# A change to a kernel

A Trainium2 kernel in Tile. Each change is traced through the code before it is run; then its result is given, and at the end why.

## The inputs

From the reference program:

~~~python
D_MODEL = 1024
BATCH = 1
SEQ = 256
DEPTH = 2
N_MIXERS = 2
N_MLA_LAYERS = (DEPTH + 1) // 2
N_SB_LAYERS = DEPTH // 2
BLOCK_Q = 128
EPS = 1e-6
MLA_HEADS = 8
MLA_Q_LORA = 384
MLA_KV_LORA = 256
MLA_NOPE = 128
MLA_ROPE = 64
MLA_V = 128
ROPE_THETA = 10000.0
POS_OFFSET_MAX = 4096
SB_HEADS = 8
SB_HEAD_DIM = D_MODEL // SB_HEADS
MEM_LEN = 256
MEM_HEADS = 4
MEM_HEAD_DIM = 128
D_FF = 4 * D_MODEL
NEG_BIG = -1e30
N_A_LAYERS = DEPTH // 2
N_B_LAYERS = DEPTH - N_A_LAYERS
ALPHA = (2.0 * DEPTH) ** 0.25
BETA = (8.0 * DEPTH) ** -0.25
LN_EPS = 1e-5
NEG_INF = -1e30
RET_HEADS = 4
RET_QK_DIM = D_MODEL // RET_HEADS
RET_V_DIM = 2 * D_MODEL // RET_HEADS
RET_CHUNK = 128
RET_IN = 2 * RET_HEADS * RET_QK_DIM + 2 * RET_HEADS * RET_V_DIM
NSA_HEADS = 16
NSA_GROUPS = 4
NSA_REP = NSA_HEADS // NSA_GROUPS
NSA_HEAD_DIM = D_MODEL // NSA_HEADS
N_BRANCH = 3
CMP_STRIDE = 16
CMP_LEN = 2 * CMP_STRIDE
CMP_HIDDEN = 256
SLC_BLOCK = 64
SLC_TOPK = 16
WINDOW = 512
Q_BLOCK = 128
def setup_inputs(seed=0):
    out = dict(first_inputs(seed))
    for name, value in second_inputs(seed + 1).items():
        if name != "x":
            out[name + "_2"] = value
    return out
def setup_inputs(seed=0):
    import zlib
    import numpy as np
    out = dict(_drawn_inputs(seed))
    spreads = {}
    factors = {'norm_mix': 3.725,
     'norm_cross': 8.0,
     'norm_mem': 7.554,
     'mla_g_q': 8.0,
     'mla_g_kv': 5.909,
     'ada_b_2': 3.32,
     'kv_ada_b_2': 29.213,
     'cmp_pe_2': 8.0,
     'cmp_b1_2': 62.566}
    for name, (base, spread) in spreads.items():
        noise = np.random.default_rng([zlib.crc32(name.encode()), seed]).standard_normal(out[name].shape)
        drawn = base * np.exp(spread * noise) if base else spread * noise
        out[name] = jnp.asarray(drawn.astype(out[name].dtype))
    for name, factor in factors.items():
        out[name] = (out[name] * factor).astype(out[name].dtype)
    return out
~~~

## The kernel

This version passes the check below. Parts that the changes do not touch are left out, as marked.

~~~python
import math
from contextlib import ExitStack
import numpy as np
import concourse.bass as bass
from concourse import mybir
F32 = mybir.dt.float32
F32R = mybir.dt.float32r
F16 = mybir.dt.float16
I32 = mybir.dt.int32
U32 = mybir.dt.uint32
AF = mybir.ActivationFunctionType
ALU = mybir.AluOpType
AX = mybir.AxisListType
PSUM = bass.MemoryType.PSUM
P = 128
S = 256
D = 1024
KT = D // P
EPS = 1e-6
# ... lines 20 to 22 left out
TWO_PI = 2.0 * math.pi
H_MLA, QL, KVL, ROPE = 8, 384, 256, 64
# ... lines 25 to 27 left out
PART = 64
GROUP = 4
EARLY = 32
W_SCALE = 1024.0
RAW_BUFS = 4
CONV_BUFS = 4
AHEAD = 4
# ... lines 35 to 49 left out
def _pack_t(w, cols=None, group=0):
    if cols is None:
        cols = [slice(i * P, (i + 1) * P) for i in range(w.shape[1] // P)]
    t = _tiles(w, cols)
    if group:
        k = w.shape[0] // P
        head = t[:group * k].reshape(group, k, P, P).transpose(1, 0, 2, 3).reshape(group * k, P, P)
        t = np.concatenate([head, t[group * k:]], axis=0)
    return _grans(t)
# ... lines 59 to 64 left out
def _consts():
# ... lines 66 to 80 left out
    cols, arrs, at = {}, [], 0
    for n, a in parts.items():
        cols[n] = (at, at + a.shape[1])
        at += a.shape[1]
        arrs.append(np.asarray(a, dtype=f))
# ... lines 86 to 102 left out
        dec.append(np.concatenate(full, axis=1))
# ... lines 104 to 112 left out
def _vectors(a):
# ... lines 114 to 123 left out
    at = 0
# ... lines 125 to 128 left out
def pack(a):
# ... lines 130 to 141 left out
    o["mla_dkv"] = _pack_t(w, [slice(i * P, (i + 1) * P) for i in range(5)] + [rope_cols], group=GROUP)
    uq, ukv = a["mla_w_uq"][0], a["mla_w_ukv"][0]
    blocks = []
    for h in range(H_MLA):
        b = h * (P + ROPE)
        r = b + P
        blocks.append(_tiles(uq, [slice(b, b + P),
                                  np.concatenate([np.arange(r, r + ROPE), np.arange(r + half, r + ROPE),
                                                  np.arange(r, r + half)])]))
        blocks.append(_tiles(ukv, [slice(h * 2 * P, h * 2 * P + P)]))
    o["mla_heads"] = _grans(np.concatenate(blocks, axis=0))
    vcols = np.concatenate([np.arange(h * 2 * P + P, (h + 1) * 2 * P) for h in range(H_MLA)])
    o["mla_v"] = _pack_v(ukv[:, vcols])
    o["mla_o"] = _pack_t(a["mla_w_o"][0])
# ... lines 156 to 167 stand in the diff
    o["ret_v"] = _pack_v(wr[:, 2 * D:4 * D])
    o["ret_qk"] = _pack_t(wr, [slice(s * D + h * 256 + j * P, s * D + h * 256 + (j + 1) * P)
                               for h in range(RET_H) for s in range(2) for j in range(2)])
    o["ret_g"] = _pack_t(wr[:, 4 * D:])
    o["ret_o"] = _pack_t(a["ret_w_o_2"][0])
    kv = a["nsa_w_kv_2"]
    order = [0, 128, 256, 384, 512, 640, 1024, 1152]
    o["nsa_k"] = _pack_t(kv, [slice(c, c + P) for c in order], group=GROUP)
# ... lines 176 to 179 left out
    o["nsa_q"] = _pack_t(wi, pairs)
    gate = np.concatenate([wi[:, D:], np.zeros((D, P - 48), wi.dtype)], axis=1)
    o["nsa_gate"] = _pack_t(gate)
    o["nsa_o"] = _pack_t(a["nsa_w_o_2"][0][np.concatenate(pairs)])
# ... lines 184 to 188 left out
    for i in range(2):
        o[f"peer_q{i}"] = _pack_t(a["peer_w_q_2"][i], group=GROUP)
# ... lines 191 to 198 left out
class Stream:
    def __init__(self, k, plan):
        self.k = k
        self.grans = [g for _, gs in plan for g in gs]
# ... lines 203 to 208 stand in the diff
        self.col = 0
    def start(self):
        while self.next_dma < min(RAW_BUFS, len(self.grans)):
            self._dma()
            self.k.early_load(self.next_dma - 1)
    def _dma(self):
        g = self.next_dma
        raw = self.k.stream.tile([P, 1024], F32, name="raw", bufs=RAW_BUFS)
        self.k.nc.sync.dma_start(raw, self.grans[g])
        self.raw[g] = raw
        self.next_dma += 1
    def _conv(self):
        g = self.next_conv
        k = self.k
        raw = self.raw.pop(g)
        h = k.stream.tile([P, 1024], F32R, name="wh", bufs=CONV_BUFS)
# ... lines 225 to 238 stand in the diff
        if self.col == 0:
# ... lines 240 to 245 stand in the diff
        self.col += cols
        if self.col == 1024:
            self.col = 0
            self.at += 1
        return h[:, c:c + cols], l[:, c:c + cols]
    def skip(self):
        if self.col:
            self.col = 0
            self.at += 1
class TileSum:
    def __init__(self, k, ps, n, start=True):
        self.k, self.ps, self.n, self.start = k, ps, n, start
    def square(self, i, src):
        sq = self.k.act.tile([P, S], F32, name="sq", bufs=2)
        self.k.nc.scalar.activation(sq, src, AF.Square)
        self.add(i, sq)
    def add(self, i, x):
# ... lines 263 to 266 left out
        elif i < self.n - 1:
# ... lines 268 to 270 left out
            k.nc.gpsimd.tensor_tensor(self.acc, prev, x, op=ALU.add)
# ... lines 272 to 275 left out
            k.later(lambda: mm(self.ps, k.ones, x, start=False, stop=True, skip_group_check=True))
class Kern:
# ... lines 278 to 283 stand in the diff
        for g in list(self.bg):
            try:
# ... lines 286 to 288 left out
    def drain_bg(self):
        while self.bg:
# ... lines 291 to 296 stand in the diff
        for d in self.defer:
            d[0] -= 1
        run = [d for d in self.defer if d[0] <= 0][:cap]
        self.defer = [d for d in self.defer if d not in run]
        return [f for _, f in run]
    def flush(self):
        d, self.defer = self.defer, []
        for _, f in d:
            f()
# ... lines 306 to 308 left out
    def v(self, name, i):
        a, b = VEC[name]
        assert a + i < b
        return self.vec[:, a + i:a + i + 1]
    def mm3(self, ps, wh, wl, xh, xl, start, stop):
        mm = self.nc.tensor.matmul
# ... lines 315 to 331 stand in the diff
                kw = dict(skip_group_check=True)
                mm(o, wh, xh[:, i, :], start=i == 0 and n % 2 == 0, stop=False, **kw)
                mm(o, wh, xl[:, i, :], start=False, stop=False, **kw)
                mm(o, wl, xh[:, i, :], start=False, stop=i == kt - 1, **kw)
        self.flush()
# ... lines 337 to 342 stand in the diff
            for i in range(kt):
                wh, wl = self.ws.block(name, P)
                self.mm3(ps, wh, wl, xh[:, i, :], xl[:, i, :], i == 0, i == kt - 1)
            for f in d:
                f()
# ... lines 348 to 353 stand in the diff
                ps = self.ps.tile([P, 512], F32, name="lin")
                pt.append(ps)
            d = self.due()
            for i in range(kt):
                wh, wl = self.ws.block(name, 512)
                for b in range(2):
                    t = slice(b * P, (b + 1) * P)
                    mm(pt[b], xh[:, i, t], wh, start=i == 0, stop=False)
                    mm(pt[b], xl[:, i, t], wh, start=False, stop=False)
                    mm(pt[b], xh[:, i, t], wl, start=False, stop=i == kt - 1)
            for f in d:
                f()
# ... lines 366 to 377 stand in the diff
        nc.vector.tensor_scalar(v, ps, 1.0 / n, eps, op0=ALU.mult, op1=ALU.add)
        return self.rstd_of(v, pool, name, width, out)
    def rstd_of(self, v, pool, name, width=S, out=None):
        nc = self.nc
        y = pool.tile([P, width], F32, name="modt", bufs=2)
        t = pool.tile([P, width], F32, name="modt", bufs=2)
        r = (out or pool).tile([P, width], F32, name=name)
        nc.scalar.activation(y, v, AF.Ln)
        nc.scalar.activation(y, y, AF.Exp, scale=-0.5)
        nc.vector.scalar_tensor_tensor(t, y, -0.5, v, op0=ALU.mult, op1=ALU.mult)
        nc.vector.tensor_mul(t, t, y)
        nc.vector.scalar_tensor_tensor(r, t, 1.5, y, op0=ALU.add, op1=ALU.mult)
        return r
    def setup(self):
# ... lines 392 to 394 left out
        self.stream = ctx.enter_context(tc.tile_pool(name="stream", bufs=1))
        self.xp = ctx.enter_context(tc.tile_pool(name="xres", bufs=1))
        arr, self.ccols = _consts()
# ... lines 398 to 404 stand in the diff
        nc.vector.memset(self.ones, 1.0)
# ... lines 406 to 416 stand in the diff
        nc, cp = self.nc, self.cp
        self.iota8 = cp.tile([P, P, 8], F16, name="iota8")
        nc.vector.tensor_copy(self.iota8, self.c("iota").unsqueeze(2).to_broadcast([P, P, 8]))
    def open_ps(self):
        es = ExitStack()
# ... lines 422 to 427 stand in the diff
    def rope_table(self):
# ... lines 429 to 431 left out
        t = tp.tile([P, S], F32, name="meanc", bufs=1)
# ... lines 433 to 435 left out
        nc.vector.tensor_scalar(t, ang, 1.0 / TWO_PI, pht, op0=ALU.mult, op1=ALU.add)
        nc.vector.tensor_scalar(t, t, 12582912.0, None, op0=ALU.add)
        nc.vector.tensor_scalar(t, t, -12582912.0, None, op0=ALU.add)
        c1 = 6.28125
        rest = TWO_PI - c1
        c2 = float(np.float32(round(rest * 2 ** 21) / 2 ** 21))
        c3 = rest - c2
# ... lines 443 to 452 left out
        nc.scalar.activation(e, self.crow, AF.Exp, scale=-1.0)
        nc.scalar.activation(e, e, AF.Ln, bias=1.0)
        nc.scalar.activation(e, e, AF.Exp, scale=-1.0)
        nc.vector.tensor_tensor(self.crow, self.crow, e, op=ALU.mult)
    def ada_gen(self):
# ... lines 458 to 461 left out
        tiles = {}
# ... lines 463 to 475 left out
        nc.vector.tensor_tensor(self.mod, self.mod, self.vec[:, a:b], op=ALU.add)
        for c0 in (8, 32, 48 + 8, 48 + 32, 96 + 8):
            nc.vector.tensor_scalar(self.mod[:, c0:c0 + 8], self.mod[:, c0:c0 + 8], 1.0, None, op0=ALU.add)
    def norm_begin(self, gname, gi, kts=KT, tag="x", pool=None, bank="sum"):
        st = {}
# ... lines 481 to 483 left out
        st["ps"] = self.ps.tile([P, S], F32, name=bank, bufs={"sum": 1, "o": 1, "s": 2}[bank])
# ... lines 485 to 487 left out
    def norm_tile(self, st, n, src):
        st["sum"].square(n, src)
        self.split(st["h"][:, n, :], st["l"][:, n, :], src, self.v(st["g"], st["gi"] + n))
# ... lines 491 to 497 stand in the diff
            if scale is None:
                nc.vector.tensor_tensor(x, ps, x, op=ALU.add)
            else:
                t = self.act.tile([P, S], F32, name="modt", bufs=2)
                nc.vector.tensor_tensor(t, ps, scale, op=ALU.mult)
# ... lines 503 to 509 stand in the diff
            if "r" not in box:
# ... lines 511 to 517 stand in the diff
        sm = pool.tile([P, 2], F32, name="sm", bufs=5)
        cm = self.c("cmask")
        for i, sl in enumerate((slice(0, P), slice(P, 384))):
            nc.vector.tensor_tensor_reduce(out=s[:, sl], in0=ps[:, sl], in1=cm[:, sl], scale=1.0, scalar=-3e38,
                                           op0=ALU.add, op1=ALU.max, accum_out=mx[:, i:i + 1])
        nc.vector.tensor_scalar(mx, mx, -scale, None, op0=ALU.mult)
# ... lines 524 to 529 stand in the diff
            nc.vector.tensor_tensor(sm, sm, gate, op=ALU.mult)
        for i, sl in enumerate((slice(0, P), slice(P, 384))):
            nc.vector.tensor_scalar(s[:, sl], s[:, sl], sm[:, i:i + 1], None, op0=ALU.mult)
        return s
    def transp(self, s, n, pool, name="pT", tb=2):
        nc = self.nc
        pt = self.ps.tile([P, 512], F32, name="t", bufs=1)
        for i in range(n):
            nc.tensor.transpose(pt[:, i * P:(i + 1) * P], s[:, i * P:(i + 1) * P], self.ident)
        r = pool.tile([P, n * P], F32, name=name, bufs=tb)
        nc.scalar.copy(r, pt[:, :n * P])
        return r
    def pv(self, pT, v0, v1):
        mm = self.nc.tensor.matmul
        o = self.ps.tile([P, S], F32, name="o", bufs=1)
        mm(o, v0, pT[:, 0:256], start=True, stop=False)
        mm(o[:, P:], v1, pT[:, 256:384], start=False, stop=True)
        return o
    class Pipe:
        def __init__(self, steps, lag):
            self.steps, self.lag, self.q = steps, list(lag) + [0], []
        def push(self, h):
            self.q.append([h, 0, None, 0])
            self.run()
        def run(self):
            for e in list(self.q):
                e[3] -= 1
                if e[3] > 0:
                    continue
                e[2] = self.steps[e[1]](e[0], e[2])
                e[3] = self.lag[e[1]]
                e[1] += 1
                if e[1] == len(self.steps):
                    self.q.remove(e)
# ... lines 564 to 569 stand in the diff
                yield
    def mla(self):
        nc, tc, ps = self.nc, self.tc, self.ps
        self.mem_load()
        st = self.norm_begin("norm_mix", 0, bank="s")
        rs = self.late(st, D, "rs")
        with tc.tile_pool(name="mla", bufs=1, reuse_waits="tile") as mp:
            cq = self.norm_begin("g_q", 0, 3, "cq", mp)
            ckv = self.norm_begin("g_kv", 0, 2, "ckv", mp, bank="o")
# ... lines 579 to 583 left out
            rr = {}
            def evac(n, p):
                if n < 3:
# ... lines 587 to 604 stand in the diff
                    nc.vector.tensor_tensor(kpe, kpe, r, op=ALU.mult)
            def pre(i):
                self.norm_tile(st, i, self.X[:, i, :])
                if i == KT - 1:
                    self.rope_table()
                    self.logexp()
            self.lin_head("mla_dkv", st["h"], st["l"], KT, evac, self.ps, "lin", pre=pre)
            self.lin_t("mla_dkv", st["h"], st["l"], KT, 6, evac, first=GROUP)
            def evac_v(g, b, p):
                if g == 0 and b == 0:
                    pk = self.ps.tile([P, S], F32, name="o", bufs=1)
# ... lines 616 to 621 stand in the diff
            self.bg.append(self.ada_gen())
            rq = rr["q"]
            self.lin_v("mla_v", ckv["h"], ckv["l"], 2, 2, evac_v)
            scale = (P + ROPE) ** -0.5
            oh = mp.tile([P, KT, S], F32R, name="oh")
            ol = mp.tile([P, KT, S], F32R, name="ol")
            mm = nc.tensor.matmul
            def scores(h, qk):
                qn, qp, kn = qk
                p = self.ps.tile([P, 512], F32, name="s", bufs=2)
                for qs, sl, ks in ((slice(0, P), slice(0, P), slice(0, P)), (slice(P, S), slice(P, 384), slice(0, S))):
                    mm(p[:, sl], qn[:, qs], kn[:, ks], start=True, stop=False)
                    mm(p[:, sl], qp[:, qs], krot[:, ks], start=False, stop=True)
                return self.soft_causal(p, scale, mp)
            def tr(h, s):
                return self.transp(s, 3, mp)
            def out(h, pT):
# ... lines 639 to 645 stand in the diff
                    t = mp.tile([P, S], F32, name=f"qk{j}", bufs=2)
                    dst.append(t)
                def evac_q(n, p):
                    nc.vector.tensor_tensor(dst[n], p, (rq, rqcs)[n], op=ALU.mult)
                def evac_k(n, p):
                    nc.vector.tensor_tensor(dst[2], p, rr["k"], op=ALU.mult)
                self.lin_t("mla_heads", cq["h"], cq["l"], 3, 2, evac_q)
                self.lin_t("mla_heads", ckv["h"], ckv["l"], 2, 1, evac_k)
                self.later(lambda h=h, dst=dst: pipe.push((h, dst)), 2)
            self.flush()
            self.bg.append(pipe.gen())
            self.mem_v(0)
            pipe.drain()
            self.nxt = self.norm_begin("norm_cross", 0)
            self.resid("mla_o", oh, ol, KT, self.nxt)
# ... lines 661 to 663 left out
    def mem_k(self, i, hook=None):
        nc = self.nc
        mp = self.mempool
# ... lines 667 to 674 left out
        def pre(n):
            if i == 0:
                self.norm_tile(st, n, self.memn[:, n, :])
                if hook:
                    hook(n)
            else:
                self.split(st["h"][:, n, :], st["l"][:, n, :], self.memn[:, n, :], self.v("norm_mem", i * KT + n))
        def evac_k(n, p):
            nc.scalar.copy(mk[:, n, :], p)
        self.lin_head(f"xa_k{i}", st["h"], st["l"], KT, evac_k, self.ps, "lin", pre=pre)
        if self.mem_r is None:
            self.mem_r = self.norm_finish(st, D, "memr", self.mempool)
            self.mem_col = self.mempool.tile([P, 2], F32, name="memcol")
        for n in range(4):
            nc.gpsimd.tensor_tensor(mk[:, n, :], mk[:, n, :], self.mem_r, op=ALU.mult)
    def cols(self, r, dst):
# ... lines 691 to 704 stand in the diff
        st = self.nxt
        rs = self.late(st, D, "rs")
        mm = nc.tensor.matmul
        scale = P ** -0.5
        with tc.tile_pool(name="cross", bufs=1, reuse_waits="tile") as mp:
            oh = mp.tile([P, 4, S], F32R, name="coh")
            ol = mp.tile([P, 4, S], F32R, name="col")
            def scores(h, q):
                p = self.ps.tile([P, 512], F32, name="s", bufs=2)
                for b in range(2):
                    mm(p[:, b * S:(b + 1) * S], q[:, b * P:(b + 1) * P], self.mk[i][:, h, :], start=True, stop=True)
                mx = mp.tile([P, 2], F32, name="mx", bufs=5)
                sm = mp.tile([P, 2], F32, name="sm", bufs=5)
                s = mp.tile([P, 2, S], F32, name="ss", bufs=3)
                nc.vector.tensor_reduce(mx, p.rearrange("p (b k) -> p b k", b=2), axis=AX.X, op=ALU.max)
                nc.vector.tensor_scalar(mx, mx, -scale, None, op0=ALU.mult)
# ... lines 721 to 726 stand in the diff
                return s
            def tr(h, s):
                pt = self.ps.tile([P, 512], F32, name="t", bufs=1)
                for m in range(2):
                    for b in range(2):
                        nc.tensor.transpose(pt[:, m * S + b * P:m * S + (b + 1) * P],
                                            s[:, b, m * P:(m + 1) * P], self.ident)
                r = mp.tile([P, 512], F32, name="pT", bufs=2)
                nc.scalar.copy(r, pt)
                return r
            def out(h, pT):
                o = self.ps.tile([P, S], F32, name="o", bufs=1)
# ... lines 739 to 745 stand in the diff
                self.later(lambda: pipe.push((n, q)))
            self.lin_t(f"xa_q{i}", st["h"], st["l"], KT, 4, evac)
            self.flush()
            if i == 0:
# ... lines 750 to 758 stand in the diff
        rs = self.late(st, D, "rs")
        with tc.tile_pool(name="mlp", bufs=1, reuse_waits="tile") as mp:
            yh = mp.tile([P, 32, S], F32R, name="yh")
            yl = mp.tile([P, 32, S], F32R, name="yl")
            def evac(n, p):
# ... lines 764 to 768 left out
                nc.vector.tensor_tensor(yl[:, n, :], y, yh[:, n, :].bitcast(F32), op=ALU.subtract)
                if n == 1:
                    rs()
            self.lin_t(f"mlp_in{i}", st["h"], st["l"], KT, 32, evac)
            r2 = mp.tile([P, S], F32, name="r2")
# ... lines 774 to 779 left out
    def sb(self):
        nc, tc = self.nc, self.tc
        st = self.nxt
        rs = self.late(st, D, "rs")
        mm = nc.tensor.matmul
        scale = P ** -0.5
        with tc.tile_pool(name="sb", bufs=1, reuse_waits="tile") as mp:
# ... lines 787 to 795 left out
            oh = mp.tile([P, KT, S], F32R, name="oh")
            ol = mp.tile([P, KT, S], F32R, name="ol")
            def scores(h, qk):
                q, k = qk
                p = self.ps.tile([P, 512], F32, name="s", bufs=2)
                mm(p[:, 0:256], k[:, 0:P], q, start=True, stop=True)
                mm(p[:, 256:384], k[:, P:], q[:, P:], start=True, stop=True)
                z = mp.tile([P, 384], F32, name="z", bufs=4)
                e = mp.tile([P, 384], F32, name="e", bufs=2)
                sp = mp.tile([P, 384], F32, name="sp", bufs=3)
                nc.scalar.activation(z, p[:, :384], AF.Copy, scale=scale)
                nc.scalar.activation(e, p[:, :384], AF.Abs, scale=scale)
                nc.scalar.activation(e, e, AF.Exp, scale=-1.0)
                nc.scalar.activation(e, e, AF.Ln, bias=1.0)
                nc.vector.scalar_tensor_tensor(sp, z, 0.0, e, op0=ALU.max, op1=ALU.add)
                for c0 in (0, 256):
                    nc.gpsimd.affine_select(sp[:, c0:c0 + P], sp[:, c0:c0 + P], pattern=[[1, P]],
                                            compare_op=ALU.is_gt, fill=0.0, base=0, channel_multiplier=-1)
                return z, sp
            def sums(h, zs):
                z, sp = zs
                p = self.ps.tile([P, 512], F32, name="t", bufs=1)
                tril = self.c("tril")
# ... lines 819 to 824 stand in the diff
                                            compare_op=ALU.is_gt, fill=NEG, base=0, channel_multiplier=-1)
                nc.scalar.activation(z, z, AF.Exp)
                return z
            def out(h, a):
# ... lines 829 to 835 stand in the diff
                    t = mp.tile([P, S], F32, name=f"qk{j}", bufs=2)
                    dst.append(t)
                def evac(n, p):
                    nc.vector.tensor_tensor(dst[n], p, box["r"], op=ALU.mult)
# ... lines 840 to 848 stand in the diff
        t = self.act.tile([P, S], F32, name="modt", bufs=2)
        (eng or self.nc.vector).tensor_scalar(t, src, self.modcol(sc, n), self.modcol(sh, n), op0=ALU.mult, op1=ALU.add)
        self.split(h, l, t)
    def final(self):
        nc = self.nc
        st = self.nxt
        r = self.norm_finish(st, D, "rs")
        self.h1 = self.act.tile([P, KT, S], F32R, name="xh", bufs=1), self.act.tile([P, KT, S], F32R, name="xl", bufs=1)
# ... lines 857 to 865 left out
    def ret(self):
        nc, tc = self.nc, self.tc
        mm = nc.tensor.matmul
        xh, xl = self.h1
        with tc.tile_pool(name="ret", bufs=1, reuse_waits="tile") as mp:
# ... lines 871 to 874 left out
            on = mp.tile([P, 16, S], F32, name="on")
# ... lines 876 to 884 left out
            def scores(h, qk):
                q, k = qk
                p = self.ps.tile([P, 512], F32, name="s", bufs=2)
                for j in range(2):
                    mm(p[:, 0:256], k[:, j, 0:P], q[:, j, :], start=j == 0, stop=j == 1)
                for j in range(2):
                    mm(p[:, 256:384], k[:, j, P:], q[:, j, P:], start=j == 0, stop=j == 1)
                a = mp.tile([P, 384], F32, name="a", bufs=2)
                nc.vector.tensor_tensor(a, p[:, :384], tab[:, 512 + h * 384:512 + (h + 1) * 384], op=ALU.mult)
                return a
            def out(h, a):
                pss = self.ps.tile([P, S], F32, name="sum", bufs=1)
                for d in range(4):
                    c = slice(h * 512 + d * P, h * 512 + (d + 1) * P)
                    o = self.pv(a, V[:, 0, c], V[:, 1, c])
                    sq = self.act.tile([P, S], F32, name="sq", bufs=2)
                    nc.scalar.activation(sq, o, AF.Square)
                    nc.vector.tensor_copy(on[:, h * 4 + d, :], o)
                    mm(pss, self.ones, sq, start=d == 0, stop=d == 3)
                return pss
            def norm(h, pss):
                r = self.rstd(pss, RET_DV, LN_EPS, self.act, "rs")
                for d in range(4):
                    o = on[:, h * 4 + d, :]
                    nc.vector.tensor_tensor(o, o, r, op=ALU.mult)
            pipe = self.Pipe([lambda h, _: scores(*h), lambda h, s: out(h[0], s), lambda h, t: norm(h[0], t)], (1, 1))
            for h in range(RET_H):
                raw = mp.tile([P, 4, S], F32, name="qkr", bufs=1)
                q = mp.tile([P, 2, S], F32, name="q", bufs=2)
                k = mp.tile([P, 2, S], F32, name="k", bufs=2)
                def evac(n, p):
# ... lines 916 to 918 left out
                    dst = (q, k)[n // 2]
# ... lines 920 to 939 left out
            pipe.drain()
# ... lines 941 to 971 left out
        m2 = self.act.tile([P, S], F32, name="meanc", bufs=1)
# ... lines 973 to 980 left out
        ps = self.ps.tile([P, 2, S], F32, name="sum", bufs=1)
# ... lines 982 to 1010 left out
    def peer(self, layer):
# ... lines 1012 to 1014 left out
        hh = self.act.tile([P, KT, S], F32R, name="xh", bufs=1)
        hl = self.act.tile([P, KT, S], F32R, name="xl", bufs=1)
# ... lines 1017 to 1029 left out
        pw = es.enter_context(tc.tile_pool(name="pw", bufs=2, space=PSUM, reuse_waits="tile"))
        iota = self.c("iota")
        tk = ExitStack()
        tp = tk.enter_context(tc.tile_pool(name="topk", bufs=1, reuse_waits="tile"))
# ... lines 1034 to 1075 left out
        def route():
            done = 0
# ... lines 1078 to 1087 left out
            for b in range(2):
                s2 = sv[b].rearrange("p (h c) k -> p h c k", c=2)
# ... lines 1090 to 1122 left out
            sm = tile2([P, 8], F32, "wsum")
# ... lines 1124 to 1135 left out
            pt = []
# ... lines 1137 to 1142 left out
            for b in range(2):
                cols = slice(b * P, (b + 1) * P)
# ... lines 1145 to 1147 left out
                ws = tp.tile([P, P], F32, name="wscaled", bufs=1)
# ... lines 1149 to 1157 left out
        def u_chunks(c0, c1, dst, per=None):
# ... lines 1159 to 1168 left out
        def w_gen(part, segs, ab):
            TB = 8
# ... lines 1171 to 1183 left out
            def product(i):
                A, B = live.pop(i)
                pt = pw.tile([P, TB, PART], F32, name="w")
# ... lines 1187 to 1190 left out
            def scale(i):
# ... lines 1192 to 1252 left out
        ps = pw.tile([P, 2, S], F32, name="w")
# ... lines 1254 to 1258 left out
    def nsa(self):
        nc, tc = self.nc, self.tc
        mm = nc.tensor.matmul
        with ExitStack() as es:
# ... lines 1263 to 1265 left out
            h1 = self.act.tile([P, KT, S], F32R, name="xh", bufs=1), self.act.tile([P, KT, S], F32R, name="xl", bufs=1)
# ... lines 1267 to 1297 left out
            def zbuild(c, p, swapped):
                for e in range(2):
                    for par in range(2):
                        src = nat[:, c * 2 + p, :] if e == par else swapped
# ... lines 1302 to 1324 left out
            pg = self.ps.tile([P, 2, 256], F32, name="lin")
# ... lines 1326 to 1352 left out
            oh = mp.tile([P, KT, S], F32R, name="kh")
            ol = mp.tile([P, KT, S], F32R, name="kl")
            cneg = self.c("cneg").rearrange("p (b n) -> p b n", b=2)
            cok = self.c("cok").rearrange("p (b n) -> p b n", b=2)
            def gate(j, e, br):
                h = (2 * (j // 4) + e) * NSA_R + j % 4
                return gates[:, :, h * 3 + br]
            def cmp_soft(j, q):
# ... lines 1361 to 1371 left out
                nc.vector.tensor_tensor(sf, sf, mx.unsqueeze(2).to_broadcast([P, 4, CMP_N]), op=ALU.subtract)
# ... lines 1373 to 1375 left out
                nc.vector.tensor_reduce(mx, sf, axis=AX.X, op=ALU.add)
                nc.vector.tensor_scalar(mx, mx, 1e-30, None, op0=ALU.max)
                nc.vector.reciprocal(mx, mx)
                for e in range(2):
                    nc.vector.tensor_tensor(mx[:, 2 * e:2 * e + 2], mx[:, 2 * e:2 * e + 2], gate(j, e, 0), op=ALU.mult)
                nc.vector.tensor_tensor(sf, sf, mx.unsqueeze(2).to_broadcast([P, 4, CMP_N]), op=ALU.mult)
                return s
            def dense_soft(j, e, br, q):
                p = j // 4
                ps = self.ps.tile([P, 512], F32, name="s", bufs=2)
# ... lines 1386 to 1392 stand in the diff
                for e in range(2):
                    for b in range(2):
                        nc.tensor.transpose(pt[:, e * S + b * P:e * S + (b + 1) * P], s[:, e, b, :], self.ident)
                pT = mp.tile([CMP_N, 512], F32, name="pcT", bufs=3)
                nc.scalar.copy(pT, pt)
                return pT
            def pc(j, pT):
                o = self.ps.tile([P, S], F32, name="o", bufs=1)
                acc[j] = o
                for e in range(2):
                    mm(o, vc[:, 2 * (j // 4) + e, :], pT[:, e * S:(e + 1) * S], start=e == 0, stop=False)
            def pd(j, e, br, pT):
                o = acc[j]
                g = 2 * (j // 4) + e
                last = e == 1 and br == 1
                mm(o, vp[:, 0, br, g, :], pT[:, 0:S], start=False, stop=False)
                mm(o[:, P:], vp[:, 1, br, g, :], pT[:, S:384], start=False, stop=last)
                if last:
                    self.split(oh[:, j, :], ol[:, j, :], o)
            def s0(it, _):
                kind, j, q, e, br = it
# ... lines 1414 to 1419 stand in the diff
            def s2(it, x):
                kind, j, q, e, br = it
                if kind == "c":
# ... lines 1423 to 1429 stand in the diff
                def go():
                    pipe.push(("c", n, q, 0, 0))
                    for e in range(2):
                        for br in range(2):
                            pipe.push(("d", n, q, e, br))
                self.later(go)
            self.lin_t("nsa_q", h1[0], h1[1], KT, 8, evac_q)
            self.flush()
            pipe.drain()
            self.ln_resid("nsa_o", oh, ol, KT, 1, 0)
# ... lines 1440 to 1465 left out
def body(tc, aps, out, stages=STAGES):
    nc = tc.nc
    with ExitStack() as ctx:
# ... lines 1469 to 1471 left out
        k.ws = Stream(k, plan_of(stages, aps))
# ... lines 1473 to 1476 left out
        k.adap = b1.enter_context(tc.tile_pool(name="ada", bufs=1))
# ... lines 1478 to 1484 stand in the diff
            k.logexp()
            k.bg.append(k.ada_gen())
        for s in stages:
            if s == "mla":
                k.mla()
            elif s == "sb":
                if s == stages[0]:
                    k.nxt = k.norm_begin("norm_mix", KT)
                    for n in range(KT):
                        k.norm_tile(k.nxt, n, k.X[:, n, :])
                        k.flush()
                k.sb()
# ... lines 1497 to 1511 left out
                    k.h1 = (k.act.tile([P, KT, S], F32R, name="xh", bufs=1),
                            k.act.tile([P, KT, S], F32R, name="xl", bufs=1))
# ... lines 1514 to 1550 left out
~~~

## The check

Each version is built for the chip and then run in the instruction-level simulator with its race detector on. The run must end, and the outputs must be finite and agree with the reference within bounds. A version can fail by a data race, a semaphore race, a deadlock, NaN or inf, wrong values, a read of memory that it has not written, or a refusal by the build. The simulator fills memory that was never written with NaN and refuses most reads of bytes that still belong to an earlier tile. Tile gives a tile its slot at its first write; tiles of one tag take their slots in the order in which the code first writes them, while other ready work may be reordered; a deadlock over slots is found when the kernel is built. The race detector takes semaphore waits and drains, with what follows from them, as order. Queue order serves between TensorE's matmuls and transposes, except in the row-tile case below; on another engine it does not order a compute instruction's write after an earlier compute instruction's read, whatever the distance. It also counts as data races, when nothing orders them, two engines on one PSUM bank and 32-partition quadrant, reads included; two matmuls from different row tiles of one tiling mode into one bank and quadrant; and two Pool instructions in which different Q7 cores both read or both write the same 16 partitions, the cores being counted from each operand's start partition. A wait on an engine's compute instruction covers its earlier compute instructions. Most reads of SBUF or PSUM bytes last written under another tensor's name are refused, padding included.

## Change 1, to the kernel above

~~~diff
--- before.py
+++ after.py
@@ -156,12 +156,12 @@
     wq = a["sb_w_qkv"][0]
     o["sb_qk"] = _pack_t(wq, [slice(s * D + h * P, s * D + (h + 1) * P) for h in range(8) for s in range(2)])
     o["sb_v"] = _pack_v(wq[:, 2 * D:])
-    o["sb_o"] = _pack_t(a["sb_w_o"][0])
+    o["sb_o"] = _pack_t(a["sb_w_o"][0], group=GROUP)
     for i in range(2):
         o[f"xa_q{i}"] = _pack_t(a["xa_w_q"][i])
         o[f"xa_k{i}"] = _pack_t(a["xa_w_kv"][i][:, :512], group=GROUP)
         o[f"xa_v{i}"] = _pack_v(a["xa_w_kv"][i][:, 512:])
-        o[f"xa_o{i}"] = _pack_t(a["xa_w_o"][i])
+        o[f"xa_o{i}"] = _pack_t(a["xa_w_o"][i], group=GROUP)
         o[f"mlp_in{i}"] = _pack_t(a["mlp_w_in"][i])
         o[f"mlp_out{i}"] = _pack_t(a["mlp_w_out"][i])
     wr = a["ret_w_in_2"][0]
@@ -203,6 +203,7 @@
         self.names = [name for name, gs in plan for _ in gs]
         self.raw = {}
         self.conv = {}
+        self.rests = []
         self.next_dma = 0
         self.next_conv = 0
         self.at = 0
@@ -225,14 +226,23 @@
         l = k.stream.tile([P, 1024], F32R, name="wl", bufs=CONV_BUFS)
         k.nc.scalar.activation(h, raw, AF.Copy)
         eng = k.nc.gpsimd if k.pool_share and (g + 1) % k.pool_share == 0 else k.nc.vector
-        eng.tensor_tensor(l, raw, h.bitcast(F32), op=ALU.subtract)
         self.conv[g] = (h, l)
         self.next_conv += 1
-        if self.next_dma < len(self.grans):
-            self._dma()
+        def rest():
+            eng.tensor_tensor(l, raw, h.bitcast(F32), op=ALU.subtract)
+            if self.next_dma < len(self.grans):
+                self._dma()
+        self.rests.append(rest)
+    def rest(self):
+        r, self.rests = self.rests, []
+        for f in r:
+            f()
     def ahead(self):
-        while self.next_conv < min(max(self.at + AHEAD, 2) if self.at else 2, len(self.grans)):
+        self.rest()
+        while self.next_conv < min(self.at + AHEAD, len(self.grans)):
             self._conv()
+            if self.next_conv <= self.at + 2:
+                self.rest()
     def block(self, name, cols):
         if self.col + cols > 1024:
             self.skip()
@@ -240,6 +250,7 @@
             self.conv.pop(self.at - 1, None)
             self.k.tick()
             self.ahead()
+            self.k.run_posts()
         assert self.names[self.at] == name, (self.names[self.at], name)
         h, l = self.conv[self.at]
         c = self.col
@@ -278,6 +289,7 @@
     def __init__(self, tc, aps, ctx):
         self.tc, self.nc, self.a, self.ctx = tc, tc.nc, aps, ctx
         self.defer = []
+        self.posts = []
         self.bg = []
         self.pool_share = 4
     def tick(self):
@@ -291,6 +303,12 @@
             self.tick()
     def logexp(self):
         self.nc.scalar.preload_act_table_set("natural_log_exp_and_others")
+    def post(self, f):
+        self.posts.append(f)
+    def run_posts(self):
+        p, self.posts = self.posts, []
+        for f in p:
+            f()
     def later(self, f, tiles=1):
         self.defer.append([tiles, f])
     def due(self, cap=3):
@@ -315,17 +333,25 @@
         mm(ps, wh, xh, start=start, stop=False)
         mm(ps, wh, xl, start=False, stop=False)
         mm(ps, wl, xh, start=False, stop=stop)
-    def lin_head(self, name, xh, xl, kt, evac, psum, tag, pre=None):
+    def lin_head(self, name, xh, xl, kt, evac, psum, tag, pre=None, look=5):
         banks = []
         for j in range(GROUP // 2):
             t = psum.tile([P, 2, S], F32, name=tag)
             banks.append(t)
         mm = self.nc.tensor.matmul
         done = 0
+        if self.ws.at == 0:
+            self.ws._conv()
+            self.ws.rest()
         for i in range(kt):
-            while pre and done < min(i + 5, kt):
+            self.run_posts()
+            while pre and done < min(i + look, kt):
                 pre(done)
                 done += 1
+                if self.ws.at == 0 and done == 2:
+                    self.ws._conv()
+                    self.ws.rest()
+            self.run_posts()
             for n in range(GROUP):
                 wh, wl = self.ws.block(name, P)
                 o = banks[n // 2][:, n % 2, :]
@@ -337,6 +363,7 @@
         for n in range(GROUP):
             evac(n, banks[n // 2][:, n % 2, :])
     def lin_t(self, name, xh, xl, kt, nt, evac, psum=None, tag="lin", first=0):
+        self.run_posts()
         for n in range(first, nt):
             ps = (psum or self.ps).tile([P, S], F32, name=tag)
             d = self.due()
@@ -348,6 +375,7 @@
             evac(n, ps)
     def lin_v(self, name, xh, xl, kt, cg, evac):
         mm = self.nc.tensor.matmul
+        self.run_posts()
         for g in range(cg):
             pt = []
             for b in range(2):
@@ -366,12 +394,14 @@
             for b in range(2):
                 evac(g, b, pt[b])
     def split(self, h, l, src, scale=None):
+        vec = self.nc.vector
+        self.run_posts()
         if scale is None:
             self.nc.scalar.activation(h, src, AF.Copy)
-            self.nc.vector.tensor_tensor(l, src, h.bitcast(F32), op=ALU.subtract)
+            self.post(lambda: vec.tensor_tensor(l, src, h.bitcast(F32), op=ALU.subtract))
         else:
             self.nc.scalar.activation(h, src, AF.Copy, scale=scale)
-            self.nc.vector.scalar_tensor_tensor(l, src, scale, h.bitcast(F32), op0=ALU.mult, op1=ALU.subtract)
+            self.post(lambda: vec.scalar_tensor_tensor(l, src, scale, h.bitcast(F32), op0=ALU.mult, op1=ALU.subtract))
     def rstd(self, ps, n, eps, pool, name, width=S, out=None):
         nc = self.nc
         v = pool.tile([P, width], F32, name="meanc", bufs=1)
@@ -398,7 +428,6 @@
         self.const = cp.tile([P, arr.shape[1]], F32, name="consts")
         self.vec = cp.tile([P, self.a["vec"].shape[1]], F32, name="vecs")
         self.X = self.xp.tile([P, KT, S], F32, name="X")
-        nc.sync.dma_start(self.vec, self.a["vec"])
         self.mod = cp.tile([P, 112], F32, name="mod")
         self.ident = self.c("ident")
         self.ones = cp.tile([P, P], F32, name="onesm")
@@ -406,11 +435,13 @@
     def early_load(self, u):
         x = lambda c0, c1: self.nc.sync.dma_start(self.X[:, c0:c1, :], self.a["xT"][:, c0:c1, :])
         if u == 0:
+            self.nc.sync.dma_start(self.vec, self.a["vec"])
             x(0, 2)
         elif u == 1:
             x(2, 4)
             x(4, 6)
             x(6, 8)
+            self.rope_load()
         elif u == 3:
             self.nc.sync.dma_start(self.const, self.a["consts"])
     def iota_table(self):
@@ -422,6 +453,8 @@
         self.ps = es.enter_context(self.tc.tile_pool(name="ps", bufs=3, space=PSUM, reuse_waits="tile"))
         return es
     def rope_load(self):
+        if not hasattr(self, "mempool"):
+            return
         self.cs = self.mempool.tile([P, S], F32, name="cs")
         self.pos = self.act.tile([P, S], I32, name="modt", bufs=2)
         self.nc.sync.dma_start(self.pos, self.a["pos"])
@@ -491,7 +524,7 @@
     def norm_finish(self, st, n, name, out=None):
         self.flush()
         return self.rstd(st["ps"], n, EPS, self.act, name, out=out)
-    def resid(self, name, oh, ol, kt, nxt, scale=None):
+    def resid(self, name, oh, ol, kt, nxt, scale=None, pre=None):
         nc = self.nc
         def evac(n, ps):
             x = self.X[:, n, :]
@@ -503,7 +536,9 @@
                 nc.vector.tensor_tensor(x, t, x, op=ALU.add)
             if nxt is not None:
                 self.norm_tile(nxt, n, x)
-        self.lin_t(name, oh, ol, kt, KT, evac)
+        if pre:
+            self.lin_head(name, oh, ol, kt, evac, self.ps, "lin", pre=pre, look=1)
+        self.lin_t(name, oh, ol, kt, KT, evac, first=GROUP if pre else 0)
     def late(self, st, n, name):
         box = {}
         def get():
@@ -511,7 +546,7 @@
                 box["r"] = self.norm_finish(st, n, name)
             return box["r"]
         return get
-    def soft_causal(self, ps, scale, pool, gate=None, sb=3):
+    def soft_causal(self, ps, scale, pool, sb=3):
         nc = self.nc
         s = pool.tile([P, 384], F32, name="ss", bufs=sb)
         mx = pool.tile([P, 2], F32, name="mx", bufs=5)
@@ -524,6 +559,9 @@
         for i, sl in enumerate((slice(0, P), slice(P, 384))):
             nc.scalar.activation(s[:, sl], s[:, sl], AF.Exp, bias=mx[:, i:i + 1], scale=scale,
                                  accum_out=sm[:, i:i + 1])
+        return s, sm
+    def soft_norm(self, s, sm, gate=None):
+        nc = self.nc
         nc.vector.tensor_scalar(sm, sm, 1e-30, None, op0=ALU.max)
         nc.vector.reciprocal(sm, sm)
         if gate is not None:
@@ -564,6 +602,13 @@
         def drain(self):
             while self.q:
                 self.run()
+        def pre(self, every, head=lambda e: e):
+            def f(i):
+                if i % every == 0:
+                    self.run()
+                while any(head(e[0]) <= i for e in self.q):
+                    self.run()
+            return f
         def gen(self):
             while self.q:
                 self.run()
@@ -587,18 +632,24 @@
                     self.norm_tile(cq, n, p)
                 elif n < 5:
                     self.norm_tile(ckv, n - 3, p)
+                    if n == 4:
+                        rr["x"] = rs()
                 else:
                     nc.scalar.copy(kpe, p)
             def lat_norms(n):
                 if n == KT - 1:
-                    rr["x"] = r = rs()
+                    self.run_posts()
+                    self.flush()
+                    r = rr["x"]
                     r2 = self.act.tile([P, S], F32, name="mean", bufs=1)
                     nc.vector.tensor_mul(r2, r, r)
-                    for key, st, m in (("q", cq, QL), ("k", ckv, KVL)):
-                        v = self.act.tile([P, S], F32, name="meanc", bufs=1)
-                        nc.vector.scalar_tensor_tensor(v, st["ps"], 1.0 / m, r2, op0=ALU.mult, op1=ALU.mult)
-                        nc.vector.tensor_scalar(v, v, EPS, None, op0=ALU.add)
-                        rr[key] = self.rstd_of(v, self.act, "r" + key, out=mp)
+                    v = mp.tile([P, 2, S], F32, name="vqk")
+                    for j, (st, m) in enumerate(((cq, QL), (ckv, KVL))):
+                        nc.vector.scalar_tensor_tensor(v[:, j, :], st["ps"], 1.0 / m, r2, op0=ALU.mult, op1=ALU.mult)
+                    nc.vector.tensor_scalar(v, v, EPS, None, op0=ALU.add)
+                    rqk = self.rstd_of(v.rearrange("p a b -> p (a b)"), mp, "rqk", 2 * S)
+                    for j, key in enumerate("qk"):
+                        rr[key] = rqk[:, j * S:(j + 1) * S]
                         nc.vector.tensor_mul(rr[key], rr[key], r)
                     nc.vector.tensor_tensor(rqcs, rr["q"], self.cs, op=ALU.mult)
                     nc.vector.tensor_tensor(kpe, kpe, self.cs, op=ALU.mult)
@@ -616,6 +667,8 @@
                     nc.tensor.matmul(pk, self.c("dup"), kpe, start=True, stop=True)
                     nc.scalar.copy(krot, pk)
                     self.cols(rr["k"], rkcol)
+                if g == 1 and b == 0:
+                    self.cols(self.mem_r, self.mem_col)
                 nc.scalar.activation(V[:, b, g * 512:(g + 1) * 512], p, AF.Copy, scale=rkcol[:, b:b + 1])
             self.mem_k(0, lat_norms)
             self.iota_table()
@@ -639,7 +692,8 @@
                 c = slice(h * P, (h + 1) * P)
                 o = self.pv(pT, V[:, 0, c], V[:, 1, c])
                 self.split(oh[:, h, :], ol[:, h, :], o)
-            pipe = self.Pipe([lambda h, _: scores(*h), lambda h, s: tr(h, s), lambda h, t: out(h[0], t)], (2, 1))
+            pipe = self.Pipe([lambda h, _: scores(*h), lambda h, s: self.soft_norm(*s), lambda h, s: tr(h, s),
+                              lambda h, t: out(h[0], t)], (1, 1, 1))
             for h in range(H_MLA):
                 dst = []
                 for j in range(3):
@@ -691,14 +745,12 @@
         pt = self.ps.tile([P, 512], F32, name="t", bufs=1)
         for j in range(2):
             self.nc.tensor.transpose(pt[:, j * P:(j + 1) * P], r[:, j * P:(j + 1) * P], self.ident)
-            self.nc.vector.tensor_copy(dst[:, j:j + 1], pt[:, j * P:j * P + 1])
+        self.nc.vector.tensor_copy(dst, pt.rearrange("p (j k) -> p j k", k=P)[:, :2, 0])
     def mem_v(self, i):
         mv = self.memkv.tile([P, 2, 512], F32, name="memv", bufs=2)
         self.mv = getattr(self, "mv", []) + [mv]
         def evac_v(g, b, p):
             self.nc.scalar.activation(mv[:, b, :], p, AF.Copy, scale=self.mem_col[:, b:b + 1])
-        if i == 0:
-            self.cols(self.mem_r, self.mem_col)
         self.lin_v(f"xa_v{i}", self.mst[i]["h"], self.mst[i]["l"], KT, 1, evac_v)
     def cross(self, i):
         nc, tc = self.nc, self.tc
@@ -721,6 +773,8 @@
                 for b in range(2):
                     nc.scalar.activation(s[:, b, :], p[:, b * S:(b + 1) * S], AF.Exp, bias=mx[:, b:b + 1], scale=scale,
                                          accum_out=sm[:, b:b + 1])
+                return s, sm
+            def norm(s, sm):
                 nc.vector.reciprocal(sm, sm)
                 for b in range(2):
                     nc.vector.tensor_scalar(s[:, b, :], s[:, b, :], sm[:, b:b + 1], None, op0=ALU.mult)
@@ -739,7 +793,8 @@
                 for m in range(2):
                     mm(o, self.mv[i][:, m, h * P:(h + 1) * P], pT[:, m * S:(m + 1) * S], start=m == 0, stop=m == 1)
                 self.split(oh[:, h, :], ol[:, h, :], o)
-            pipe = self.Pipe([lambda h, _: scores(*h), lambda h, s: tr(h, s), lambda h, t: out(h[0], t)], (2, 1))
+            pipe = self.Pipe([lambda h, _: scores(*h), lambda h, s: norm(*s), lambda h, s: tr(h, s),
+                              lambda h, t: out(h[0], t)], (1, 1, 1))
             def evac(n, p):
                 q = mp.tile([P, S], F32, name="q", bufs=2)
                 nc.vector.tensor_tensor(q, p, rs(), op=ALU.mult)
@@ -750,9 +805,9 @@
                 self.bg.append(pipe.gen())
                 self.mem_k(1)
                 self.mem_v(1)
-            pipe.drain()
+                pipe.drain()
             self.nxt = self.norm_begin("norm_mlp", i * KT)
-            self.resid(f"xa_o{i}", oh, ol, 4, self.nxt)
+            self.resid(f"xa_o{i}", oh, ol, 4, self.nxt, pre=pipe.pre(1, lambda e: e[0]))
     def mlp(self, i):
         nc, tc = self.nc, self.tc
         st = self.nxt
@@ -819,6 +874,8 @@
                 mm(p[:, 0:256], tril, sp[:, 0:256], start=True, stop=False)
                 mm(p[:, P:256], self.ones, sp[:, 256:384], start=False, stop=True)
                 mm(p[:, 256:384], tril, sp[:, 256:384], start=True, stop=True)
+                return z, p
+            def weights(z, p):
                 nc.vector.tensor_tensor(z, z, p[:, :384], op=ALU.subtract)
                 for c0 in (0, 256):
                     nc.gpsimd.affine_select(z[:, c0:c0 + P], z[:, c0:c0 + P], pattern=[[1, P]],
@@ -829,7 +886,8 @@
                 c = slice(h * P, (h + 1) * P)
                 o = self.pv(a, V[:, 0, c], V[:, 1, c])
                 self.split(oh[:, h, :], ol[:, h, :], o)
-            pipe = self.Pipe([lambda h, _: scores(*h), lambda h, s: sums(h, s), lambda h, t: out(h[0], t)], (2, 1))
+            pipe = self.Pipe([lambda h, _: scores(*h), lambda h, s: sums(h, s), lambda h, t: weights(*t),
+                              lambda h, t: out(h[0], t)], (1, 1, 1))
             for h in range(8):
                 dst = []
                 for j in range(2):
@@ -840,9 +898,8 @@
                 self.lin_t("sb_qk", st["h"], st["l"], KT, 2, evac)
                 self.later(lambda h=h, dst=dst: pipe.push((h, dst)))
             self.flush()
-            pipe.drain()
             self.nxt = self.norm_begin("norm_cross", KT)
-            self.resid("sb_o", oh, ol, KT, self.nxt)
+            self.resid("sb_o", oh, ol, KT, self.nxt, pre=pipe.pre(2, lambda e: e[0]))
     def modcol(self, base, n):
         return self.mod[:, base + n:base + n + 1]
     def modulate(self, h, l, src, sc, sh, n, eng=None):
@@ -1386,7 +1443,7 @@
                 k = kT[:, br, p, e, :]
                 mm(ps[:, 0:P], q[:, 0:P], k[:, 0:P], start=True, stop=True)
                 mm(ps[:, P:384], q[:, P:], k, start=True, stop=True)
-                return self.soft_causal(ps, 1.0, mp, gate=gate(j, e, 1 + br), sb=5)
+                return self.soft_causal(ps, 1.0, mp, sb=5)
             acc = {}
             def cmp_tr(s):
                 pt = self.ps.tile([CMP_N, 512], F32, name="t", bufs=1)
@@ -1414,6 +1471,9 @@
                 if kind == "c":
                     return cmp_soft(j, q)
                 return dense_soft(j, e, br, q)
+            def sn(it, x):
+                kind, j, q, e, br = it
+                return x if kind == "c" else self.soft_norm(*x, gate=gate(j, e, 1 + br))
             def s1(it, x):
                 kind, j, q, e, br = it
                 return cmp_tr(x) if kind == "c" else self.transp(x, 3, mp, tb=4)
@@ -1423,7 +1483,7 @@
                     pc(j, x)
                 else:
                     pd(j, e, br, x)
-            pipe = self.Pipe([s0, s1, s2], (3, 2))
+            pipe = self.Pipe([s0, sn, s1, s2], (2, 1, 2))
             def evac_q(n, p):
                 q = mp.tile([P, S], F32, name="q", bufs=3)
                 nc.scalar.activation(q, p, AF.Copy, scale=HD ** -0.5)
@@ -1478,7 +1538,6 @@
         mem = ExitStack()
         if "mla" in stages:
             k.mempool = mem.enter_context(tc.tile_pool(name="mem", bufs=1))
-            k.rope_load()
         k.ws.start()
         if "mla" not in stages:
             k.iota_table()
~~~

### Trace

1. Hunks in order.
- `pack`: `sb_o` and `xa_o{i}` get `group=GROUP`.
- `Stream`: the low-half subtract and the next raw DMA move into `rests`; `ahead` converts up to `at + AHEAD`; tags raw, wh, wl, 4 slots each.
- `block`, `Kern`: `posts`, `post`, `run_posts`.
- `lin_head`: `look`, two early `_conv` calls, `run_posts`. `lin_t`, `lin_v`: `run_posts` at entry.
- `split`: the write of `l` becomes a post.
- `setup`, `early_load`, `rope_load`: the vec load and rope load move.
- `resid`: optional `pre` through `lin_head`.
- `soft_causal` splits into itself and `soft_norm`; `Pipe.pre` is new.
- `mla`: `rs()` earlier, merged `vqk`/`rqk`, `mem_col` earlier, four pipe steps. `cols`: one copy.
- `cross`, `sb`, `nsa`: an extra pipe step each; bank tags s, t, o.
- `body`: `k.rope_load()` removed.

2. Packing. `xa_o` has k=4: `t[:16]` goes from (n,k) to (k,n), the order in which `lin_head` takes blocks (i outer, n inner). The rest follow n-major for `lin_t(first=4)`. That is 32 blocks, 4 granules. `sb_o`: k=8, 64 blocks, 8 granules. `_pack_t` and the `first=GROUP if pre else 0` argument agree, and `mla_o` gets neither. Consistent.

3. Stream, first trips. `start` issues raw 0..3. The first `lin_head` has `at == 0`: `_conv` g0, rest, DMA g4. After `done == 2`: g1, rest, DMA g5. First `block`: `ahead` converts g2 and g3 and leaves both rests pending (3 <= 2 is false). At at=1, `self.rest()` emits l2 and l3 with DMAs g6 and g7, then converts g4. At at=n the rest of granule n+2 is emitted, two granules before its use. Is `raw.pop(g)` ever empty? At at=n, g=n+3 is popped and DMAs have reached n+6. Do the four wh slots suffice? g4 is converted at at=1, when every g0 block has been emitted. `raw`, `h`, `l` and `eng` are locals of each `_conv` call, so the closure binds its own. Closed.

4. Is `l` written before it is read? `lin_head` runs posts after the `pre` loop and before its matmuls; `lin_t` and `lin_v` run them on entry; `block` runs them at each new granule. Readers in `mla`, `cross`, `sb` and the printed `nsa_q` call use those routes. Readers inside lines 1017–1029, 1159–1168 and 1267–1297 are left out, so whether one reads a low half directly cannot be settled here.

5. Do moved loads precede their readers? `vec` is loaded at u=0 before `x(0, 2)`; its first printed reader is `norm_tile`, through `self.v`, inside `mla`. Lines 1473–1476 are left out. `rope_load` runs at u=1; `k.mempool` is set before `k.ws.start()`, so `hasattr` holds when "mla" is staged. Its readers are in `rope_table` at `i == KT - 1` and in `lat_norms`. Const still loads at u=3. Closed.

6. MLA latents. `rs()` at evac n=4 flushes and reads the "s" bank, whose eight squares were issued during the head's `pre`. `lat_norms(7)` calls `run_posts` and `flush`, so the sums of cq ("sum" bank) and ckv ("o" bank) are complete in code before `st["ps"]` is read. `vqk` is [P,2,256]; each `scalar_tensor_tensor` has one PSUM input, legal by the Trainium skill's PSUM page (at most one PSUM tensor input). `rqk` is 512 wide, with mp's own modt tiles; growth is a few KiB and the pool total cannot be formed. `mem_r` exists after `mem_k(0)`, and `mem_col` is filled at g=1 before `mem_v(0)` reads it. `cols` copies [P,2] from columns 0 and 128 of one "t" tile after both transposes. Sound.

7. `post` delays a read of PSUM `o`, which has one slot. Can a second `pv` be written first? With lags (1,1,1) an item finishes at its fourth run, oldest first. MLA: pushes come one per head, with a granule start and `lin_t` entries between. The flush pushes h=7 and does out(4); `lin_v` runs posts; the ticks of `xa_v0`'s four granules do out(5), out(6), out(7), each followed by `run_posts`. `drain` finds nothing.
Cross: the flush does out(0). For i=1, `pre(0)` does out(1), `pre(1)` out(2), `pre(2)` out(3), with `run_posts` around each; trip i needs head i, done in time. For i=0 the background ticks empty the pipe.
SB: the flush does out(4); `pre(0)`, `pre(2)`, `pre(4)` do out(5), out(6), out(7). Trip 7 reads head 7, written at trip 4. Closed there.

8. NSA, lags (2,1,2): item m reaches `s2` at run m+5, the old total. go(n) therefore finishes group n-1, ending with the `split` of j=n-1. go(6) runs after tile 7's matmuls; then `evac_q(7)`, then the flush runs go(7), whose first run calls `pc(6)` and writes a new `o`. Nothing between runs posts, so the subtract reading the old `o` (j=5) is emitted only at the next `split`, later in the code. The same happens between j=6 and j=7, in `drain`. Stale data or deadlock? The old tile keeps its slot until all its readers are done, so the new matmul waits for the subtract. The subtract needs only old `o` and `oh[:, 5, :]`, both produced earlier, and nothing that hangs on the new `o`; other ready work may be reordered, so it can go first. There is no cycle. The cost is a wait, though this rests on scheduling freedom.

9. Other delayed sources. `norm_tile` on a "lin" tile: each `split` runs the previous post first, so at most one tile is pending, with three slots; evac 3's post runs at `lin_t` entry before bank reuse. In `modulate`, `t` has two modt slots and one pending post. Residual sources are `X`, not rewritten before the post. Closed.

10. Buffers of the longer pipes. MLA and cross `ss` (3): scores(h) writes after tr(h-2) in the same run, so at most three live. SB: `p` on "t" is read by weights(h-2) before sums(h-1) takes the slot; `z` (4) lives from scores to out, and out(h-3) precedes scores(h). NSA: `sm` (5) lives three runs, `ss` (5) as before. `soft_norm` returns `s`; cross's `norm` ends in the old `return s`; `sn` passes "c" items unchanged. Entries are (h, …), so `lambda e: e[0]` gives h. Banks: lin 3, sum 1, o 1, s 2, t 1, eight as before; the early `norm_begin` takes "sum", which neither pipe uses.

11. Weighing. No printed line reads a low half before its post, and no slot cycle was found. The riskiest access is the late subtract on `o` in NSA; it is closed by `self.post(lambda: vec.tensor_tensor(l, src, h.bitcast(F32), op=ALU.subtract))` depending only on finished work. Remaining doubts are that slot ordering, unseen direct readers of low halves, and MLA space. The forecast is a pass.

Verdict before the run: it passes the check (chance of passing: 73 in 100).

### Result

The version deadlocked.

~~~text
DeadlockException: Deadlock detected!
Tile raw_23769 (needed by I-23770, InstDMACopy from kernel.py::218) is waiting for a slot of tag 'raw' (without tag= or offset=, a tile's tag is its name) of pool 'stream' (bufs=4); all of that tag's slots are held by raw_23081, raw_23242, raw_23403, raw_23735.
Tile o_23562 (needed by I-23563, InstMatmult from kernel.py::1460) is waiting for a slot of tag 'o' (without tag= or offset=, a tile's tag is its name) of pool 'ps' (bufs=1); all of that tag's slots are held by o_23433.
If the tiles on a line above must be live at the same time, raise bufs= for their tag or give some of them another tag.
  line 1605, in kernel: with tile.TileContext(nc) as tc:
~~~

## Trying a fix

The message's second line names `o_23562`, first written by the matmul at line 1460, in `pc`, while `o_23433` holds the one "o" slot. The flush runs go(7), whose first run calls `pc(6)`. Tile 5's low-half subtract, made a post by change 1's `split`, is still unemitted: it reads the old `o` and comes only at `split` of j=6, after that matmul. Step 8 saw this order but relied on reordering. The build shows that the subtract did not get ahead; likely it stands behind VectorE work fed by later TensorE scores. The first line's `raw_23769` likely waits for a subtract stuck the same way. `drain` repeats the order at `pc(7)`. A repair can emit the pending subtract before the new `o`; `pc` covers both, and the other printed pipes run posts between their heads.

~~~diff
--- before.py
+++ after.py
@@ -1455,4 +1455,5 @@
                 return pT
             def pc(j, pT):
+                self.run_posts()
                 o = self.ps.tile([P, S], F32, name="o", bufs=1)
                 acc[j] = o
~~~

With the posts run at the entry of `pc`, every access to the old `o` is in the code before the next matmul that needs its slot, as before the change, while the subtract keeps a delay after `split`. The patch adds no tile and no space. The remaining risk is a second fault behind this one: a slot wait elsewhere, or a low half read directly in a left-out part. That the raw wait is only a consequence is likely, not certain. Chance of passing: 82 in 100.

The patched version passed the check.

The run confirms that emitting the pending posts at the entry of `pc` removes the deadlock, and that the raw wait needed no repair of its own; the patched version was not run on a chip. It does not show which instructions held the subtract back. The patch cures the fault for the check and gives up only delay of that post. `pv` and cross's `out` take the same slot and still rely on posts run by their callers.

## Why change 1 failed

The build's message reports a matmul in `pc` that waits for the one "o" slot, which the earlier tile still holds. The rule that decides the case is this: a single slot stays held until its tile's last reader is done, and a reader written after the next tile's first write is not sure to be moved ahead of it. Before the change `split` emitted its subtract at once, so the last `pd` of each group ended with the last read of `o`, before the next `pc`. In earlier NSA groups of the changed version, the next granule's `self.k.run_posts()` kept that order.

On a chip. The build stops while the instructions are being ordered, so no program exists and nothing reaches a chip.

The trace in hindsight. Step 8 reached the place and the order of events, then closed it wrongly with "other ready work may be reordered, so it can go first". That sentence permits reordering; it does not promise that a late subtract overtakes older vector work. The absence of a data dependency was taken as proof that no cycle exists, and order on the vector engine was not traced.

Between the `pc(6)` matmul and the posted subtract stand vector instructions of the same five runs, such as `soft_norm` for later items, some of which need TensorE results written after that matmul. Kept in written order, they would close a ring; this link is inferred from the code, and no run isolates it.

Step 8 also noted the same pattern between j=6 and j=7; the patched version removes it too, as `pc` empties the posts first. Step 11 called the access the riskiest and closed it on the same assumption.

To carry over. When a change postpones the last read of a single-slot tile, check on every path, the final flush and drain included, that the read is emitted before the next tile of that tag is first written. Do not rely on the scheduler moving it forward.
